# A change to a kernel

A Trainium2 kernel in raw Bass. Each change is traced through the code before it is run; then its result is given, and at the end why.

## The inputs

From the reference program:

~~~python
D_MODEL = 1024
BATCH = 1
SEQ = 128
DEPTH = 2
DEC_BATCH = 1
DEC_SEQ = 256
PAST_LEN = 128
GRID_W = 64
GROUP_W = D_MODEL // 4
HEAD_DIM = 64
MIX_W = 4 * GROUP_W
CONV_W = GROUP_W
MLA_HEADS = GROUP_W // HEAD_DIM
MLA_NOPE = HEAD_DIM
MLA_ROPE = HEAD_DIM // 2
MLA_V = HEAD_DIM
Q_LORA = D_MODEL // 4
KV_LORA = D_MODEL // 8
RET_HEADS = GROUP_W // HEAD_DIM
RET_DK = HEAD_DIM
RET_DV = HEAD_DIM
RET_CHUNK = 64
POOL_WINDOWS = (2, 4, 8, 16)
POOL_GROUPS = 4
POOL_CH = GROUP_W // POOL_GROUPS
PEER_HEADS = 8
PEER_N_KEYS = 128
PEER_EXPERTS = PEER_N_KEYS * PEER_N_KEYS
PEER_TOPK = 16
PEER_QDIM = 128
PEER_HALF = PEER_QDIM // 2
ROPE_BASE = 10000.0
AXIS_PAIRS = MLA_ROPE // 4
Q_BLOCK = 128
TOKEN_BLOCK = 128
EPS = 1e-6
OFF_MLA = 3 * CONV_W
OFF_RET = OFF_MLA + Q_LORA + KV_LORA + MLA_ROPE
OFF_POOL = OFF_RET + 4 * GROUP_W
IN_COLS = OFF_POOL + GROUP_W
kernel_name = 'hybrid_diffusion_prefix_step'
~~~

The reference program's inputs, by name, type and shape:

~~~text
x_prompt: float32 [1, 128, 1024]
x_sample: float32 [1, 256, 1024]
cache_mla_ckv: float32 [1, 2, 128, 128]
cache_mla_krope: float32 [1, 2, 128, 32]
state_ret: float32 [1, 2, 2, 4, 64, 64]
c: float32 [1, 1024]
c_ctx: float32 [1024]
w_mod: float32 [2, 1024, 6144]
b_mod: float32 [2, 6144]
norm1: float32 [2, 1024]
norm2: float32 [2, 1024]
w_in: float32 [2, 1024, 2464]
conv_w: float32 [2, 3, 256]
mla_q_norm: float32 [2, 256]
mla_w_uq: float32 [2, 256, 4, 96]
mla_kv_norm: float32 [2, 128]
mla_w_uk: float32 [2, 128, 4, 64]
mla_w_uv: float32 [2, 128, 4, 64]
ret_decay_logit: float32 [2, 2, 4]
pool_w: float32 [2, 4, 64, 64]
pool_scale: float32 [2, 256]
w_out: float32 [2, 1024, 1024]
peer_w_q: float32 [2, 1024, 1024]
peer_subkeys: float32 [2, 8, 2, 128, 64]
peer_u: float32 [2, 16384, 1024]
peer_v: float32 [2, 16384, 1024]
norm_f: float32 [1024]
~~~

## The kernel

This version passes the check below. Parts that the changes do not touch are left out, as marked.

~~~python
from contextlib import ExitStack
import numpy as np
import concourse.bass as bass
from concourse import mybir
F32 = mybir.dt.float32
U32 = mybir.dt.uint32
ALU = mybir.AluOpType
ACT = mybir.ActivationFunctionType
AX = mybir.AxisListType.X
P = 128
D = 1024
DC = D // P
DEPTH = 2
SEQ = 128
DEC = 256
PAST = 128
GROUP_W = D // 4
HD = 64
HEADS = GROUP_W // HD
ROPE = HD // 2
QK = HD + ROPE
Q_LORA = D // 4
KV_LORA = D // 8
GRID_W = 64
WINDOWS = (2, 4, 8, 16)
EPS = 1e-6
SM_SCALE = float(QK) ** -0.5
K_SCALE = float(HD) ** -0.5
OFF_MLA = 3 * GROUP_W
OFF_RET = OFF_MLA + Q_LORA + KV_LORA + ROPE
OFF_POOL = OFF_RET + 4 * GROUP_W
LAT = Q_LORA + KV_LORA + ROPE
PEER_H = 8
N_KEYS = 128
EXPERTS = N_KEYS * N_KEYS
# ... lines 36 to 54 stand in the diff
M_OF = [0, 1, 1, 2, 3, 3]
XBUF = [0, 1, 2, 0, 1, 2]
PROJ = [[0], [1, 2], [4, 3], [5]]
POS = [0, 0, 1, 1, 0, 1]
SH1, SC1, G1, SH2, SC2, G2 = range(6)
def nk_of(m):
    return 1 if STREAM[m] == 0 else 3
def projection(m):
    ts = PROJ[m]
    got = [("zm", t) for t in ts] + [("wide", m, "conv", t) for t in ts]
    for old, new in (("conv", "mixed"), ("mixed", "qk")):
        for t in ts:
            got += [("turn", m, old, t), ("wide", m, new, t)]
    for t in ts:
        got += [("turn", m, "qk", t), ("rvg", t)]
    return got
PARTS = ["conv", "mixed", "qk"]
TURNED = {"conv": 4, "mixed": 2, "qk": 4}
def staged(m, part, t):
    return (PARTS.index(part) * len(PROJ[m]) + PROJ[m].index(t)) % 4
def beats(stage):
    kind, *a = stage
    if kind == "start":
        return [(1, [("vec",)])]
    if kind in ("logs", "rms"):
        return [(1, [])]
    if kind == "modrow":
        return [(7, [("modrow", *a)])]
    if kind == "modcol":
# ... lines 84 to 174 left out
def shares(pe, dve):
    return min((max(PACE_US, pe + ROW_US * (G - n), dve + DOTS_US + ADD_US * n), n) for n in range(G))
# ... lines 177 to 308 left out
def schedule():
    def beats_of(stages):
        return [(w, (stage, i)) for stage in stages for i, (w, _) in enumerate(beats(stage))]
    def side_by_side(stages, others):
        main, side = [(beats(stage)[i][0], (stage, i)) for stage, i in stages], beats_of(others)
        total, n, at, got = sum(w for w, _ in main), len(side), 0, []
        for w, beat in main:
            got.append(beat)
            at += w
            while side and n - len(side) < n * at / total:
# ... lines 319 to 322 left out
    def along(t, work):
        work = [(loads(stage)[i], (stage, i)) for stage, i in work]
        def deal(level):
            gaps, left = [[] for _ in range(NG)], list(work)
            for i in range(1, NG - TAIL):
                pe = dve = 0.0
                while left:
                    p, v = left[0][0]
                    if gaps[i] and shares(pe + p, dve + v)[0] > level:
# ... lines 332 to 335 left out
        level = shares(0.0, 0.0)[0]
# ... lines 337 to 345 left out
    project_0 = [beat for _, beat in beats_of([("in", 0)])]
    side = [(("mla", 0), 0)] + plain([("logs",), ("decay", 0), ("rms", 1), ("rms", 2), ("keys", 0)])
    order += project_0[:IN_FIRST]
    for k, beat in enumerate(project_0[IN_FIRST:]):
        n = len(project_0) - IN_FIRST
        order += [beat] + side[len(side) * k // n:len(side) * (k + 1) // n]
    order += side_by_side(mixers(0)[1:], mod_stages(0, range(4, 10)) + [("modscale", 0, 2)])
    order += queries(0) + [(("score", 0), 0)] + rows_of(0)
    project = [beat for _, beat in beats_of([("in", 1)])]
    picking = plain([("topk", 0, 0)])
    beside = [beat for _, beat in beats_of([("ln", 1, 1), ("ln", 1, 2)])]
    beside += picking[:GATE_BEAT] + project[:IN_HEAD // 2] + picking[GATE_BEAT:] + project[IN_HEAD // 2:IN_HEAD]
    picking = plain([("topk", 0, 1)])
    n = len(project) - IN_HEAD
    late = []
    for k in range(n):
        late += [project[IN_HEAD + k]] + picking[len(picking) * k // n:len(picking) * (k + 1) // n]
    order += beside
    order += along(0, late + mixers(1) + queries(1) + search(1, 1, 1) + plain(mod_stages(0, range(10, 12)) + [("gatey", 0)]))
    order += along(1, plain([("finish", 0)] + choose(1)[2:] + choose(2) + mod_stages(1, range(12))
                            + [("modscale", 1, 1), ("modscale", 1, 2), ("keys", 1), ("decay", 1), ("gatey", 1)]))
    order += along(2, plain([("finish", 1), ("ln", 1, 4), ("ln", 1, 3), ("in", 2)]) + mixers(2) + queries(2) + search(2, 3, 2)
                   + plain([("gatey", 2)]))
    order += along(3, plain([("finish", 2), ("ln", 1, 5), ("in", 3)]) + mixers(3) + queries(3) + search(3, 4, 1) + plain([("gatey", 3)]))
    order += along(4, plain([("finish", 3)] + choose(4)[2:] + choose(5) + [("gatey", 4)]))
    order += along(5, plain([("finish", 4), ("gatey", 5)]))
    order += [beat for _, beat in beats_of([("finish", 5)])]
    return order
def vector_share():
# ... lines 375 to 384 stand in the diff
    return share
VECTOR_SHARE = vector_share()
def on_vector(n):
    return n % G >= G - VECTOR_SHARE[n // PICKS, n % PICKS // G]
VECTOR_ROWS = [0]
for _n in range(len(M_OF) * PICKS):
    VECTOR_ROWS.append(VECTOR_ROWS[-1] + on_vector(_n))
def vector_rows(n):
    return VECTOR_ROWS[n + 1]
def tensor_rows(n):
    return n + 1 - VECTOR_ROWS[n + 1]
def plan():
    ring, taken = 6, 2
    order = schedule()
    bank, place, blocks, value, total = {}, {}, [], {}, {}
    uses, at, size = [0] * ring, 0, ring
    for what, i, *_ in order:
        if what == "groups":
            if size == ring:
                size, at = ring - taken, 0
            continue
        for key in beats(what)[i][1]:
            bank[key] = (at, uses[at])
            place[key] = len(place)
            uses[at] += 1
            at = (at + 1) % size
        if i == 0:
            blocks += list(weight_blocks(what))
            for name, key in announced(what):
                total[name] = total.get(name, 0) + 1
                value[name, key] = total[name]
    blocks.sort(key=lambda b: place[b[3]])
    return ring, taken, uses, order, bank, blocks, value
def hybrid_step(nc, a, c, outs):
# ... lines 419 to 432 left out
    with ExitStack() as ctx:
        def sb(name, shape, dt=F32):
            return ctx.enter_context(nc.sbuf_tensor(name, shape, dt))
        def sem(name):
            return ctx.enter_context(nc.semaphore(name))
        ident = sb("ident", [P, P])
# ... lines 439 to 488 left out
        at[0] = 0
        s_sb = part(2048)
        cand = part(2048)
        tv = part(256).rearrange("p (n k) -> p n k", k=TOPK)
        ti = part(256).bitcast(U32).rearrange("p (n k) -> p n k", k=TOPK)
        tif = part(256).rearrange("p (n k) -> p n k", k=TOPK)
        cv = part(128).rearrange("p (n k) -> p n k", k=TOPK)
        sel = part(128).bitcast(U32).rearrange("p (n k) -> p n k", k=TOPK)
        sel2 = part(256).bitcast(U32).rearrange("p (q n) -> p q n", q=2)
        self_ = part(256).rearrange("p (q n) -> p q n", q=2)
        e12 = part(256).rearrange("p (q n) -> p q n", q=2)
        assert at[0] <= 6144, at[0]
        rel = s_sb[:, 1024:1024 + 6 * P].rearrange("p (r n) -> p r n", r=2)
        vec_rows = scratch[0:96, 0:2 * P].rearrange("p (r n) -> p r n", r=2)
        qpT = sb("qpT", [P, PEER_H, DEC])
        shared = qpT[:, :, :].rearrange("p h n -> p (h n)")
        probs = shared[:, 0:4 * 384].rearrange("p (h n) -> p h n", h=4)
        by_token = shared.rearrange("p (n c) -> p n c", n=4)
        pT = sb("pT", [P, 2, 384])
        krr = sb("krr", [P, 2, ROPE])
        stat = sb("stat", [P, 64])
        inn = shared[:, 0:4 * DEC].rearrange("p (h i n) -> p h i n", h=2, i=2)
        o_tok = sb("o_tok", [P, 2, GROUP_W])
        state_out = shared[0:HD, 6 * DEC:8 * DEC]
        product = pT[:, :, :].rearrange("p g n -> p (g n)")[:, 0:512]
        query_row = [product, o_tok[:, :, :].rearrange("p i n -> p (i n)")]
        eidx = sb("eidx", [P, 2, PICKS], U32)
        gates = sb("gates", [P, 2, PICKS])
        ubuf = sb("ubuf", [P, U_SLOTS, D])
# ... lines 518 to 524 stand in the diff
        psum = [ctx.enter_context(nc.psum_tensor(f"bank{i}", [P, 512], F32)) for i in range(RING - TAKEN)]
        h2_bank = ctx.enter_context(nc.psum_tensor("h2_bank", [P, TAKEN, 512], F32))
        psum += [h2_bank[:, i, :] for i in range(TAKEN)]
        ysum = ctx.enter_context(nc.psum_tensor("ysum", [P, 2, 512], F32))
        bank_filled = [sem(f"bank_filled{i}") for i in range(RING)]
        bank_free = [sem(f"bank_free{i}") for i in range(RING)]
        cond_padded = sem("cond_padded")
        pair_sum_ready = sem("pair_sum_ready")
        cond_ready = sem("cond_ready")
        abs_logit_ready = sem("abs_logit_ready")
        log1p_ready = sem("log1p_ready")
        decay_log_ready = sem("decay_log_ready")
        mrow_ready = sem("mrow_ready")
        mods_ready = sem("mods_ready")
        rms_ready = sem("rms_ready")
        zm_ready = sem("zm_ready")
        sk_ready = sem("sk_ready")
        decay_arg_ready = sem("decay_arg_ready")
        decay_exp_ready = sem("decay_exp_ready")
        decay_col_ready = sem("decay_col_ready")
        sumsq_ready = sem("sumsq_ready")
        std_ready = sem("std_ready")
        xn_ready = sem("xn_ready")
        hT_ready = sem("hT_ready")
        za_ready = sem("za_ready")
        rqk_ready = sem("rqk_ready")
        zp_ready = sem("zp_ready")
        staged_ready = sem("staged_ready")
        rvg_ready = sem("rvg_ready")
# ... lines 554 to 598 left out
        u_landed = [sem(f"u_landed{i}") for i in range(U_SLOTS)]
        v_landed = [sem(f"v_landed{i}") for i in range(V_SLOTS)]
        u_free = sem("u_free")
        v_free = sem("v_free")
        v_added = sem("v_added")
        gelu_done = sem("gelu_done")
        coef_done = sem("coef_done")
        diag_built = sem("diag_built")
# ... lines 607 to 628 left out
        def mrow(l, j):
            home = vbuf[:, 0, :] if l == 0 and j < 10 else hT[:, 0:4, :].rearrange("p f n -> p (f n)")
            return home[:, 512 * (j % 2):512 * (j % 2) + 512]
        def block_home(n):
            if slot_of[n] < WSLOTS:
                return wring[:, slot_of[n], :, :]
            rows = ubuf[:, 0:4, :] if slot_of[n] == WSLOTS else vbuf[:, 1:5, :]
# ... lines 636 to 671 left out
        QNORM, CONVW, POOLS, BMOD = 48, 52, 64, VC
        block = ctx.enter_context(nc.Block())
        @block.sync
        def _(sp):
# ... lines 676 to 689 left out
            sp.dma_start(ident[:, :], c["ident"]).then_inc(ident_landed, 16)
# ... lines 691 to 716 left out
        def _(pe):
# ... lines 718 to 721 left out
            def start(_):
# ... lines 723 to 726 left out
                pe.transpose(ps[:, 0:VC], vec_rows[0:VC, 0, :], ident[0:VC, 0:VC])
                pe.transpose(ps[:, VC:VC + 96], vec_rows[0:96, 1, :], ident[0:96, 0:96]).then_inc(bank_filled[slot("vec")], 1)
# ... lines 729 to 747 left out
            def keys(l):
# ... lines 749 to 751 left out
                for b in range(2):
                    pe.wait_ge(bank_free[slot("sk", l, b)], use("sk", l, b))
                    ps = psum[slot("sk", l, b)]
                    for i in range(4):
                        h = 4 * b + i
                        mm = pe.transpose(ps[:, P * i:P * i + P], cand[:, P * h:P * h + P], ident[:, :])
                    mm.then_inc(bank_filled[slot("sk", l, b)], 1)
            def ln(which, t):
# ... lines 760 to 762 left out
                for b in range(2):
# ... lines 764 to 766 left out
                    for k in range(4):
                        mm = pe.transpose(ps[:, P * k:P * k + P], xn[:, P * (4 * b + k):P * (4 * b + k) + P], ident[:, :])
                    mm.then_inc(bank_filled[slot(*key)], 1)
                yield
                if which == 2:
                    pe.wait_ge(hT_ready, nth("hT", (which, t)))
                    for b in range(2):
# ... lines 774 to 776 left out
                        for k in range(4):
                            mm = pe.transpose(ps[:, P * k:P * k + P], hT[:, 4 * b + k, cc], ident[:, :])
                        mm.then_inc(bank_filled[slot(*key)], 1)
                    yield
            def project(m):
# ... lines 782 to 791 left out
                for key in projection(m):
# ... lines 793 to 799 left out
                    else:
# ... lines 801 to 804 left out
                        for k in range(TURNED[part]):
                            mm = pe.transpose(ps[:, P * k:P * k + P], by_token[:, staged(m, part, t), P * k:P * k + P], ident[:, :])
                        mm.then_inc(bank_filled[slot(*key)], 1)
                    yield
            def mla(m):
# ... lines 810 to 812 left out
                for t in TILES[m]:
                    i, cc = tok(m, t)
                    if s == 1 and i == 0:
                        pe.wait_ge(bank_free[slot("ctxT", m)], use("ctxT", m))
                        ps = psum[slot("ctxT", m)]
                        pe.transpose(ps[:, 0:P], ctx_ckv[:, :], ident[:, :]).then_inc(bank_filled[slot("ctxT", m)], 1)
# ... lines 819 to 821 left out
                    for k in range(3):
                        mm = pe.transpose(ps[:, P * k:P * k + P], lat[:, i, P * k:P * k + P], ident[:, :])
                    mm.then_inc(bank_filled[slot("latT", t)], 1)
                    yield
                for t in TILES[m]:
# ... lines 827 to 837 left out
                    for h in range(HEADS):
                        mm = pe.transpose(ps[0:QK, P * h:P * h + P], q_tok[:, QK * h:QK * h + QK], ident[:, :])
# ... lines 840 to 843 left out
                for h in range(HEADS):
# ... lines 845 to 847 left out
                    for k in range(nk):
# ... lines 849 to 852 left out
                        mm = pe.matmul(ps[HD:QK, P * k:P * k + P], kr, ident[:, :], start=True, stop=True)
# ... lines 854 to 862 left out
                for t in TILES[m]:
# ... lines 864 to 874 left out
                    for h in range(HEADS):
                        pe.wait_ge(bank_free[slot("pT", t, h)], use("pT", t, h))
                        ps = psum[slot("pT", t, h)]
                        for k in range(nk):
                            mm = pe.transpose(ps[:, P * k:P * k + P], probs[:, h, P * k:P * k + P], ident[:, :])
# ... lines 880 to 890 left out
            def ret(m):
                l, s, nt = LAYER[m], STREAM[m], len(TILES[m])
                T = P * nt
# ... lines 894 to 933 left out
                for t in TILES[m]:
# ... lines 935 to 939 left out
                    for k in range(2):
                        mm = pe.transpose(ps[:, P * k:P * k + P], o_tok[:, i, P * k:P * k + P], ident[:, :])
                    mm.then_inc(bank_filled[slot("yrT", t)], 1)
                    yield
            def pool_(m):
                l, s, nt = LAYER[m], STREAM[m], len(TILES[m])
                T = P * nt
# ... lines 947 to 972 left out
            def gate(which, n, l, s):
                pe.wait_ge(bank_free[slot("modcol", l, 5 if which == 1 else 11)], use("modcol", l, 5 if which == 1 else 11) + 1)
                for b in range(2):
# ... lines 976 to 978 left out
                    for k in range(4):
                        col = modc[:, l, 8 * kind + 4 * b + k, s:s + 1]
                        mm = pe.matmul(ps[:, P * k:P * k + P], col.to_broadcast([P, P]), ident[:, :], start=True, stop=True)
# ... lines 982 to 999 left out
            def query(m):
                T = P * len(TILES[m])
                for t in TILES[m]:
                    pe.wait_ge(hT_ready, nth("hT", (2, t)))
                if len(TILES[m]) == 1:
# ... lines 1005 to 1012 left out
                    for b in range(2):
# ... lines 1014 to 1016 left out
                        for i in range(4):
                            mm = pe.transpose(psum[slot(*key)][:, P * i:P * i + P], query_row[b][:, P * i:P * i + P], ident[:, :])
# ... lines 1019 to 1026 left out
                        ps = psum[slot(*key)]
                        for k in range(DC):
                            mm = pe.matmul(ps[:, 0:T], w[:, k, P * i:P * i + P], hT[:, k, span(TILES[m])], start=(k == 0), stop=(k == DC - 1))
                        mm.then_inc(bank_filled[slot(*key)], 1)
                        yield
            def score(t):
                m = M_OF[t]
                _, cc = tok(m, t)
                pe.wait_ge(sk_ready, nth("sk", LAYER[m]))
                for b in range(4):
                    pe.wait_ge(bank_free[slot("s", t, b)], use("s", t, b))
                    ps = psum[slot("s", t, b)]
                    for i in range(4):
                        h, g = 4 * (b // 2) + i, HD * (b % 2)
                        pe.wait_ge(qp_ready, nth("qp", (m, h)))
                        mm = pe.matmul(ps[:, P * i:P * i + P], qpT[g:g + HD, h, cc], skT[g:g + HD, h, :], start=True, stop=True)
                    mm.then_inc(bank_filled[slot("s", t, b)], 1)
            def gatey(t):
                gate(2, t, LAYER[M_OF[t]], STREAM[M_OF[t]])
                yield
            def groups(t, lo, hi):
                def group(i, first, last):
                    rows = [r for r in range(G) if not on_vector(PICKS * t + G * i + r)]
                    for r in rows:
                        pick = PICKS * t + G * i + r
                        n = tensor_rows(pick)
                        pe.wait_ge(v_landed[pick % V_SLOTS], 16 * (pick // V_SLOTS + 1))
                        pe.wait_ge(diag_built, n)
                        for b in range(2):
# ... lines 1056 to 1069 stand in the diff
                    groups(i, *more)
                    continue
                kind, *n = stage
                if kind == "start":
                    beat_of(i, stage, running, start, *n)
                elif kind == "modrow":
                    beat_of(i, stage, running, modrow, *n)
                elif kind == "modcol":
                    beat_of(i, stage, running, modcol, *n)
                elif kind == "keys":
                    beat_of(i, stage, running, keys, *n)
                elif kind == "ln":
                    beat_of(i, stage, running, ln, *n)
                elif kind == "in":
                    beat_of(i, stage, running, project, *n)
                elif kind == "mla":
                    beat_of(i, stage, running, mla, *n)
                elif kind == "ret":
                    beat_of(i, stage, running, ret, *n)
                elif kind == "pool":
                    beat_of(i, stage, running, pool_, *n)
                elif kind == "out":
                    beat_of(i, stage, running, out, *n)
                elif kind == "q":
                    beat_of(i, stage, running, query, *n)
                elif kind == "score":
                    beat_of(i, stage, running, score, *n)
                elif kind == "gatey":
                    beat_of(i, stage, running, gatey, *n)
        @block.scalar
        def _(act):
            def std(key, *parts):
                act.wait_ge(sumsq_ready, nth("sumsq", key))
                for dst, src, n in parts:
                    ins = act.activation(dst, src, ACT.Sqrt, scale=1.0 / n, bias=EPS)
                ins.then_inc(std_ready, 1)
            def start(_):
                act.wait_ge(bank_filled[slot("vec")], use("vec"))
                act.activation(cols[:, :], psum[slot("vec")][:, 0:VC + 96], ACT.Copy)\
# ... lines 1109 to 1114 left out
            def logs():
                act.wait_ge(abs_logit_ready, nth("abs_logit", 0))
                act.activation(logit[:, 1, :], logit[:, 1, :], ACT.Exp, scale=-1.0).then_inc(act_done, 1)
                act.wait_ge(act_done, 1)
                act.activation(logit[:, 2, :], logit[:, 1, :], ACT.Ln, bias=1.0).then_inc(log1p_ready, 1)
            def modrow(l, j):
# ... lines 1121 to 1125 left out
                act.activation(mrow(l, j), psum[slot("modrow", l, j)][:, :], ACT.Copy)\
# ... lines 1127 to 1129 left out
            def keys(l):
                for b in range(2):
                    act.wait_ge(bank_filled[slot("sk", l, b)], use("sk", l, b))
                    act.activation(skT[:, 4 * b:4 * b + 4, :].rearrange("p h n -> p (h n)"), psum[slot("sk", l, b)][:, 0:512], ACT.Copy)\
# ... lines 1134 to 1136 left out
            def decay_(l):
# ... lines 1138 to 1140 left out
                for r in range(2):
                    for h in range(HEADS):
                        k = 8 * l + 4 * r + h
                        act.activation(dcol[:, r, h, :], pos3[:, r, :], ACT.Exp, scale=log_decay[:, k:k + 1]).then_inc(decay_col_ready, 1)
            def rms(t):
                std(("ln", 1, t), (stat[:, 47 + t:48 + t], stat[:, 2:3], D))
            def ln(which, t):
# ... lines 1148 to 1150 left out
                if early(which, t):
                    act.wait_ge(bank_filled[slot("xnT", 2, 0, 1)], use("xnT", 2, 0, 1))
                    act.wait_ge(rms_ready, nth("rms", t))
                    act.activation(xn[:, :], x[:, XBUF[t], :], ACT.Copy, scale=stat[:, 47 + t:48 + t]).then_inc(xn_ready, 1)
# ... lines 1155 to 1158 left out
                for b in range(2):
# ... lines 1160 to 1162 left out
                    for k in range(4):
                        f = 4 * b + k
                        ins = act.activation(hT[:, f, cc], ps[:, P * k:P * k + P], ACT.Identity,
                                             scale=moda[:, l, which - 1, s, f:f + 1],
# ... lines 1167 to 1172 left out
                if which == 2:
                    for b in range(2):
                        act.wait_ge(bank_filled[slot("h2tok", t, b)], use("h2tok", t, b))
                        act.activation(h2[:, XBUF[t], 512 * b:512 * b + 512], psum[slot("h2tok", t, b)][:, 0:512], ACT.Copy)\
# ... lines 1177 to 1180 left out
            def project(m):
# ... lines 1182 to 1184 left out
                for key in projection(m):
# ... lines 1186 to 1188 left out
                    if kind == "zm":
                        act.activation(zm[:, i, :], ps[:, 0:LAT], ACT.Copy).then_inc(bank_free[slot(*key)], 1)
                        act.wait_ge(bank_free[slot(*key)], use(*key) + 1)
                        act.sem_inc(zm_ready, 1)
                    elif kind == "wide":
                        part = key[2]
                        n = P * TURNED[part]
                        if part == "mixed":
                            act.activation(zp[:, i, :], ps[:, n:512], ACT.Copy)
                        if part == "qk" and STREAM[M_OF[t]] == 0:
                            act.activation(rk[:, :], ps[:, GROUP_W:512], ACT.Copy)
                        act.activation(by_token[:, staged(m, part, t), 0:n], ps[:, 0:n], ACT.Copy).then_inc(bank_free[slot(*key)], 1)
# ... lines 1201 to 1204 left out
                    elif kind == "turn":
# ... lines 1206 to 1208 left out
                        act.activation(dst, ps[:, 0:P * n].rearrange("p (k n) -> p k n", k=n), ACT.Copy).then_inc(bank_free[slot(*key)], 1)
# ... lines 1210 to 1214 left out
                    else:
                        act.activation(rv[:, i, 0, :], ps[:, 0:GROUP_W], ACT.Copy)
# ... lines 1217 to 1220 left out
            def mla(m):
# ... lines 1222 to 1226 left out
                if s == 1:
                    act.wait_ge(picked_ready, nth("picked", (TILES[m][0] - 1, 1)))
                    act.wait_ge(bank_filled[slot("ctxT", m)], use("ctxT", m))
                    act.activation(ckvT[:, 0:P], psum[slot("ctxT", m)][:, 0:P], ACT.Copy)\
# ... lines 1231 to 1233 left out
                for t in TILES[m]:
# ... lines 1235 to 1241 left out
                    for k in range(2):
                        act.activation(qlT[:, k, cc], ps[:, P * k:P * k + P], ACT.Identity,
                                       scale=cols[:, QNORM + 2 * l + k:QNORM + 2 * l + k + 1])
                    k0 = P * (i + nk - len(TILES[m]))
                    act.activation(ckvT[:, k0:k0 + P], ps[:, 2 * P:3 * P], ACT.Copy).then_inc(bank_free[slot("latT", t)], 1)
# ... lines 1247 to 1249 left out
                for t in TILES[m]:
# ... lines 1251 to 1253 left out
                    act.activation(qT[0:QK, :, cc], psum[slot("qT", t)][0:QK, 0:512], ACT.Copy)\
# ... lines 1255 to 1258 left out
                for h in range(HEADS):
                    act.wait_ge(bank_filled[slot("kT", m, h)], use("kT", m, h))
                    act.activation(kT[0:QK, h, 0:P * nk], psum[slot("kT", m, h)][0:QK, 0:P * nk], ACT.Copy)\
# ... lines 1262 to 1265 left out
                for k in range(nk):
                    act.wait_ge(bank_filled[slot("v", m, k)], use("v", m, k))
                    act.activation(vtok[:, k, :], psum[slot("v", m, k)][:, 0:GROUP_W], ACT.Copy)\
# ... lines 1269 to 1272 left out
                for t in TILES[m]:
# ... lines 1274 to 1276 left out
                    for h in range(HEADS):
# ... lines 1278 to 1280 left out
                        act.activation(probs[:, h, 0:P * nk], ps[:, 0:P * nk], ACT.Exp, scale=SM_SCALE,
# ... lines 1282 to 1285 left out
                    for h in range(HEADS):
# ... lines 1287 to 1289 left out
                        act.activation(pT[:, h % 2, 0:P * nk], psum[slot("pT", t, h)][:, 0:P * nk], ACT.Copy)\
# ... lines 1291 to 1293 left out
                        if h % 2:
                            act.wait_ge(bank_filled[slot("o", t, h // 2)], use("o", t, h // 2))
                            act.activation(yT[:, 2 + h // 2, cc], psum[slot("o", t, h // 2)][:, 0:P], ACT.Copy)\
# ... lines 1297 to 1300 left out
            def ret(m):
                for h in range(HEADS + 1):
                    yield
                if STREAM[m] == 0:
# ... lines 1305 to 1308 left out
                    act.activation(state_out[:, :], psum[slot("st", m)][0:HD, 0:512], ACT.Copy)\
# ... lines 1310 to 1315 left out
                for t in TILES[m]:
# ... lines 1317 to 1322 left out
                    act.activation(yT[:, 4:6, cc], ps[:, 0:2 * P].rearrange("p (k n) -> p k n", k=2), ACT.Copy)\
# ... lines 1324 to 1327 left out
            def pool_(m):
                T = P * len(TILES[m])
                l = LAYER[m]
                for b in range(2):
                    act.wait_ge(bank_filled[slot("pl", m, b)], use("pl", m, b))
                    act.activation(pooled[:, b, 0:T], psum[slot("pl", m, b)][:, 0:T], ACT.Copy)\
# ... lines 1334 to 1337 left out
                for b in range(2):
                    act.wait_ge(bank_filled[slot("plo", m, b)], use("plo", m, b))
                    act.activation(yT[:, 6 + b, span(TILES[m])], psum[slot("plo", m, b)][:, 0:T], ACT.Identity, scale=cols[:, POOLS + 2 * l + b:POOLS + 2 * l + b + 1])\
# ... lines 1341 to 1344 left out
            def out(m):
                for b in range(2):
                    act.wait_ge(bank_filled[slot("gate", 1, m, b)], use("gate", 1, m, b))
                    act.activation(gate_row[:, 512 * b:512 * b + 512], psum[slot("gate", 1, m, b)][:, 0:512], ACT.Copy)\
# ... lines 1349 to 1355 left out
            def query(m):
                T = P * len(TILES[m])
                if STREAM[m] == 0:
                    act.wait_ge(state_stored, 16 * (LAYER[m] + 1))
                if len(TILES[m]) == 1:
                    for b in range(2):
                        key = ("qw", m, b)
                        act.wait_ge(bank_filled[slot(*key)], use(*key))
                        act.activation(query_row[b], psum[slot(*key)][:, 0:512], ACT.Copy).then_inc(bank_free[slot(*key)], 1)
# ... lines 1365 to 1367 left out
                    for b in range(2):
                        key = ("qt", m, b)
                        act.wait_ge(bank_filled[slot(*key)], use(*key))
                        act.activation(qpT[:, 4 * b:4 * b + 4, span(TILES[m])], psum[slot(*key)][:, 0:512].rearrange("p (h n) -> p h n", h=4), ACT.Copy)\
# ... lines 1372 to 1376 left out
                for h in range(PEER_H):
                    act.wait_ge(bank_filled[slot("qp", m, h)], use("qp", m, h))
                    act.activation(qpT[:, h, span(TILES[m])], psum[slot("qp", m, h)][:, 0:T], ACT.Copy)\
# ... lines 1380 to 1383 left out
            def score(t):
# ... lines 1385 to 1388 left out
                for b in range(4):
                    act.wait_ge(bank_filled[slot("s", t, b)], use("s", t, b))
                    act.activation(s_sb[:, 512 * b:512 * b + 512], psum[slot("s", t, b)][:, 0:512], ACT.Copy)\
                       .then_inc(bank_free[slot("s", t, b)], 1)
                    act.wait_ge(bank_free[slot("s", t, b)], use("s", t, b) + 1)
                    act.sem_inc(scores_ready, 1)
            def topk(t, g):
                for _ in range(12):
                    yield
                act.wait_ge(gate_arg_ready, nth("gate_arg", (t, g)))
                act.activation(cv[:, 4 * g:4 * g + 4, :], cv[:, 4 * g:4 * g + 4, :], ACT.Exp).then_inc(gate_exp_ready, 1)
                for _ in range(7):
                    yield
            def finish(t):
                yield
                if t >= 3:
                    std(("final", t), (stat[:, 1:2], stat[:, 0:1], D))
                    act.wait_ge(final_ready, nth("final", t))
                    dst = y_prompt[0] if t == 3 else y_sample[0, P * (t - 4):P * (t - 4) + P, :]
                    act.dma_start(dst, xn[:, :]).then_inc(y_stored, 16)
                    yield
            def groups(t, lo, hi):
                def group(i):
                    act.wait_ge(u_free, PICKS * t + G * i + G)
                    act.activation(act_dot[:, :], dot[:, :], ACT.Gelu_apprx_tanh).then_inc(gelu_done, 1)
                    for r in range(G):
                        if r == 0:
                            act.wait_ge(coef_done, i + (NG * t + 1))
                        if on_vector(PICKS * t + G * i + r):
                            continue
# ... lines 1419 to 1425 stand in the diff
                        act.wait_ge(bank_free[RING - TAKEN + b], USES[RING - TAKEN + b] + 1)
                    if t:
                        act.wait_ge(u_free, PICKS * t)
                    for b in range(TAKEN):
                        act.activation(h2_bank[:, b, :], h2[:, XBUF[t], 512 * b:512 * b + 512], ACT.Copy).then_inc(h2_placed, 1)
                for i in range(lo, hi):
                    group(i)
            running = {}
            for stage, i, *more in ORDER:
                if stage == "groups":
                    groups(i, *more)
                    continue
                kind, *n = stage
                if kind == "start":
                    beat_of(i, stage, running, start, *n)
                elif kind == "logs":
                    beat_of(i, stage, running, logs)
                elif kind == "rms":
                    beat_of(i, stage, running, rms, *n)
                elif kind == "modrow":
                    beat_of(i, stage, running, modrow, *n)
                elif kind == "keys":
                    beat_of(i, stage, running, keys, *n)
                elif kind == "decay":
                    beat_of(i, stage, running, decay_, *n)
                elif kind == "ln":
                    beat_of(i, stage, running, ln, *n)
                elif kind == "in":
                    beat_of(i, stage, running, project, *n)
# ... lines 1455 to 1474 left out
        def _(dve):
# ... lines 1476 to 1484 left out
            def start(_):
# ... lines 1486 to 1489 left out
                dve.tensor_reduce(pair_sum[:, :], ident[:, :].rearrange("p (g r) -> p r g", g=4)[:, 0:2, :], AX, ALU.add).then_inc(pair_sum_ready, 1)
# ... lines 1491 to 1517 left out
            def decay_(l):
# ... lines 1519 to 1526 left out
                for h in range(HEADS):
# ... lines 1528 to 1531 left out
                    dve.scalar_tensor_tensor(out=mid, in0=ident[:, :], scalar=K_SCALE, in1=mid, op0=ALU.mult, op1=ALU.add).then_inc(dve_done, counted())
# ... lines 1533 to 1638 left out
            def conv(m):
                T = P * len(TILES[m])
# ... lines 1641 to 1643 left out
                u, acc = xn[:, 0:T], xn[:, 256:256 + T]
                for f in range(2):
# ... lines 1646 to 1650 left out
                    dve.tensor_scalar(acc, u, w(1), None, ALU.mult).then_inc(dve_done, counted())
                    dve.wait_ge(dve_done, steps[0])
                    dve.scalar_tensor_tensor(out=acc[:, 1:T], in0=u[:, 0:T - 1], scalar=w(0), in1=acc[:, 1:T],
                                                  op0=ALU.mult, op1=ALU.add).then_inc(dve_done, counted())
                    dve.wait_ge(dve_done, steps[0])
                    dve.scalar_tensor_tensor(out=acc[:, 0:T - 1], in0=u[:, 1:T], scalar=w(2), in1=acc[:, 0:T - 1],
                                                  op0=ALU.mult, op1=ALU.add).then_inc(dve_done, counted())
                    dve.wait_ge(dve_done, steps[0])
                    ins = dve.tensor_tensor(yT[:, f, span(TILES[m])], acc, za[:, f, span(TILES[m])], ALU.mult)
# ... lines 1660 to 1665 left out
            def ret(m):
                l, s, nt = LAYER[m], STREAM[m], len(TILES[m])
                T = P * nt
# ... lines 1669 to 1775 left out
            def topk(t, g):
# ... lines 1777 to 1792 left out
                top, total = stat[:, 32 + H2 * g:32 + H2 * g + H2], stat[:, 40 + H2 * g:40 + H2 * g + H2]
# ... lines 1794 to 1824 left out
                dve.tensor_reduce(total, cv[:, hs, :], AX, ALU.add).then_inc(dve_done, counted())
                dve.wait_ge(dve_done, steps[0])
                dve.reciprocal(total, total).then_inc(dve_done, counted())
                dve.wait_ge(dve_done, steps[0])
                dve.tensor_tensor(gates[:, t % 2, ns].rearrange("p (h k) -> p h k", h=H2), cv[:, hs, :],
                                      total.unsqueeze(2).to_broadcast([P, H2, TOPK]), ALU.mult).then_inc(dve_done, counted())
                dve.wait_ge(dve_done, steps[0])
                yield
            def finish(t):
                dve.wait_ge(v_free, tensor_rows(PICKS * t + PICKS - 1))
                halves = [slice(512 * b, 512 * b + 512) for b in range(2)]
                for b in range(2):
                    dve.tensor_tensor(acc[:, halves[b]], ysum[:, b, :], acc[:, halves[b]], ALU.add).then_inc(dve_done, counted())
                dve.wait_ge(dve_done, steps[0])
                dve.sem_inc(y_taken, 1)
                for b in range(2):
                    key = ("gate", 2, t, b)
                    dve.wait_ge(bank_filled[slot(*key)], use(*key))
                    dve.tensor_tensor(acc[:, halves[b]], acc[:, halves[b]], psum[slot(*key)][:, 0:512], ALU.mult).then_inc(bank_free[slot(*key)], 1)
                for b in range(2):
                    key = ("gate", 2, t, b)
                    dve.wait_ge(bank_free[slot(*key)], use(*key) + 1)
                    ins = dve.tensor_tensor(x[:, XBUF[t], halves[b]], x[:, XBUF[t], halves[b]], acc[:, halves[b]], ALU.add)
                    if b:
                        ins.then_inc(updated_ready, 1)
                        dve.wait_ge(updated_ready, nth("updated", t))
                    else:
                        ins.then_inc(dve_done, counted())
                        dve.wait_ge(dve_done, steps[0])
                yield
                if t >= 3:
                    if t == 3:
                        dve.wait_ge(normf_landed, 16)
                    else:
                        dve.wait_ge(y_stored, 16 * (t - 3))
                    xt = x[:, XBUF[t], :]
                    dve.tensor_tensor_reduce(xn[:, :], xt, xt, 1.0, 0.0, ALU.mult, ALU.add, stat[:, 0:1]).then_inc(dve_done, counted())
                    dve.wait_ge(dve_done, steps[0])
                    rstd(stat[:, 1:2], ("final", t))
                    dve.scalar_tensor_tensor(out=xn[:, :], in0=xt, scalar=stat[:, 1:2], in1=normf,
                                                 op0=ALU.mult, op1=ALU.mult).then_inc(final_ready, 1)
                    dve.wait_ge(final_ready, nth("final", t))
                    yield
            def groups(t, lo, hi):
                def add_rows(i):
                    for r in range(G):
                        n = PICKS * t + G * i + r
                        if not on_vector(n):
# ... lines 1873 to 1882 stand in the diff
                        n = PICKS * t + G * i + r
# ... lines 1884 to 1900 stand in the diff
                if stage == "groups":
                    groups(i, *more)
                    continue
                kind, *n = stage
                if kind == "start":
                    beat_of(i, stage, running, start, *n)
                elif kind == "logs":
                    beat_of(i, stage, running, logs)
                elif kind == "rms":
                    beat_of(i, stage, running, rms, *n)
                elif kind == "modcol":
                    beat_of(i, stage, running, modcol, *n)
                elif kind == "modscale":
                    beat_of(i, stage, running, modscale, *n)
                elif kind == "decay":
                    beat_of(i, stage, running, decay_, *n)
                elif kind == "ln":
                    beat_of(i, stage, running, ln, *n)
                elif kind == "in":
                    beat_of(i, stage, running, project, *n)
                elif kind == "mla":
                    beat_of(i, stage, running, mla, *n)
                elif kind == "conv":
                    beat_of(i, stage, running, conv, *n)
                elif kind == "ret":
                    beat_of(i, stage, running, ret, *n)
                elif kind == "out":
                    beat_of(i, stage, running, out, *n)
                elif kind == "topk":
                    beat_of(i, stage, running, topk, *n)
                elif kind == "finish":
                    beat_of(i, stage, running, finish, *n)
        @block.gpsimd
        def _(pool):
            def fetch(rows, buf, landed, slots, n):
                t, p = n // PICKS, n % PICKS
                pool.indirect_dma_start(buf[:, n % slots, :], None, rows, bass.IndirectOffsetOnAxis(eidx[:, t % 2, p:p + 1], 0))\
                    .then_inc(landed[n % slots], 16)
            def fetch_u(n):
                if n >= U_SLOTS:
                    pool.wait_ge(u_free, n - U_SLOTS + 1)
                fetch(u_rows, ubuf, u_landed, U_SLOTS, n)
            def fetch_v(n):
                held = n - V_SLOTS
                if held >= 0 and on_vector(held):
                    pool.wait_ge(v_added, vector_rows(held))
                elif held >= 0:
                    pool.wait_ge(v_free, tensor_rows(held))
                fetch(v_rows, vbuf, v_landed, V_SLOTS, n)
            pool.dma_start(kvn[:, :], kv_norm(0)).then_inc(kvn_landed[0], 16)
            pool.wait_ge(w_landed[slot_of[FIRST_BLOCKS - 2]], landed_at[FIRST_BLOCKS - 2])
            for dst, src in SMALL:
                pool.dma_start(dst, src).then_inc(small_landed, 16)
            for dst, src in layer_loads(0):
                pool.dma_start(dst, src).then_inc(layer_landed[0], 16)
            pool.dma_start(keys_home, keys_rows(0)).then_inc(keys_landed[0], 16)
            for i in range(2):
                pool.dma_start(x[:, 1 + i, :], a["x_sample"][0, P * i:P * i + P, :]).then_inc(x_landed[1 + i], 16)
            total = PICKS * len(M_OF)
            for n in range(total):
# ... lines 1961 to 1969 stand in the diff
    u = np.arange(3 * P)[None, :] - P - np.arange(P)[:, None]
    rel = np.stack([np.maximum(u, 0), np.maximum(-u, 0)], 1).astype(f)
    p = np.arange(P)
    fwd = np.stack([p + 1, p + P + 1, P - 1 - p], 1)
    bwd = np.stack([DEC - p, DEC - P - p, p], 1)
    pos3 = np.stack([fwd, bwd], 1).astype(f)
    pairs = ROPE // 4
    inv = (np.float32(10000.0) ** (-np.arange(pairs, dtype=f) / pairs)).astype(f)
    t = np.arange(DEC)
    ar = (t // GRID_W).astype(f)[:, None] * inv
    ac = (t % GRID_W).astype(f)[:, None] * inv
    ang = np.concatenate([ar, ar, ac, ac], -1)
    sign = np.repeat(np.array([-1, 1, -1, 1], f), pairs)
    rope = np.stack([np.cos(ang), np.sin(ang) * sign], 1).astype(f)
    rope = rope.reshape(2, P, 2, ROPE).transpose(1, 0, 2, 3)
    def window(L):
        out = np.zeros((L, 4, L), f)
        q = np.arange(L)
        for g, w in enumerate(WINDOWS):
            lo, hi = np.clip(q - w // 2, 0, L), np.clip(q + w // 2, 0, L)
            k = np.arange(L)[:, None]
            out[:, g, :] = ((k >= lo) & (k < hi)) / (hi - lo).astype(f) - (k == q)
        return out
    ws = window(DEC)
    band = np.stack([window(SEQ), ws[0:P, :, 0:P], ws[P:, :, P:]], 1)
    edge = np.stack([ws[P:, :, P - 8:P], ws[0:P, :, P:P + 8]], 1)
    return {"ident": np.eye(P, dtype=f), "iota16": np.arange(TOPK, dtype=f), "rel": rel, "pos3": pos3,
            "rope": np.ascontiguousarray(rope), "band": band, "edge": edge}
# ... lines 1998 to 2021 left out
~~~

## The check

Each version is built for the chip and then run in the instruction-level simulator with its race detector on. The run must end, and the outputs must be finite and agree with the reference within bounds. A version can fail by a data race, a semaphore race, a deadlock, NaN or inf, wrong values, a read of memory that it has not written, or a refusal by the build. The simulator fills memory that was never written with NaN and refuses most reads of bytes that still belong to an earlier tile.

## Change 1, to the kernel above

~~~diff
--- before.py
+++ after.py
@@ -36,19 +36,20 @@
 TOPK = 16
 PICKS = PEER_H * TOPK
 LOWEST = -3.0e38
-G = 4
-U_SLOTS = G + 2
-V_SLOTS = G + 2
+G = 2
+LAG = 2
+U_SLOTS = 6
+V_SLOTS = 6
 NG = PICKS // G
 DIAGS = 4
-TAIL = 2
+TAIL = 4
 IN_HEAD = 4
 GATE_BEAT = 11
 IN_FIRST = 1
 FIRST_BLOCKS = 5
-ROW_US, ADD_US, DOTS_US = 2.1, 1.3, 5.4
+ROW_US, ADD_US, DOTS_US = 2.1, 1.3, 2.7
 HANDOVER_US = 0.5
-PACE_US = 9.6
+PACE_US = 4.8
 TILES = [[0], [1, 2], [3], [4, 5]]
 STREAM = [0, 1, 0, 1]
 LAYER = [0, 0, 1, 1]
@@ -375,10 +376,11 @@
     share, pe, dve = {}, 0.0, 0.0
     for what, i, *more in schedule():
         if what == "groups":
-            if more[0]:
-                share[i, more[0] - 1] = shares(pe, dve)[1]
+            if more[0] >= LAG:
+                share[i, more[0] - LAG] = shares(pe, dve)[1]
             if more[1] == NG:
-                share[i, more[0]] = 1
+                for k in range(NG - LAG, NG):
+                    share[i, k] = 1
             pe = dve = 0.0
         else:
             pe, dve = pe + loads(what)[i][0], dve + loads(what)[i][1]
@@ -518,7 +520,7 @@
         vbuf = sb("vbuf", [P, V_SLOTS, D])
         dot = sb("dot", [P, G])
         act_dot = sb("act_dot", [P, G])
-        coef = sb("coef", [P, 2, G])
+        coef = sb("coef", [P, LAG + 1, G])
         diag = sb("diag", [P, DIAGS, P])
         acc = sb("acc", [P, D])
         logit = acc[:, 0:48].rearrange("p (n k) -> p n k", n=3)
@@ -1056,14 +1058,15 @@
                             mm = pe.matmul(ysum[:, b, :], diag[:, (n - 1) % DIAGS, :], vbuf[:, pick % V_SLOTS, 512 * b:512 * b + 512],
                                            start=first and r == rows[0], stop=last and r == rows[-1], skip_group_check=True)
                         mm.then_inc(v_free, 1)
-                if lo <= 1 < hi:
+                if lo <= LAG < hi:
                     if t:
                         pe.wait_ge(y_taken, nth("y_taken", t - 1))
                     group(0, True, False)
-                for i in range(max(lo - 1, 1), hi - 1):
+                for i in range(max(lo - LAG, 1), hi - LAG):
                     group(i, False, False)
                 if hi == NG:
-                    group(NG - 1, False, True)
+                    for i in range(NG - LAG, NG):
+                        group(i, False, i == NG - 1)
             running = {}
             for stage, i, *more in ORDER:
                 if stage == "groups":
@@ -1419,7 +1422,7 @@
                         n = tensor_rows(PICKS * t + G * i + r)
                         if n > DIAGS:
                             act.wait_ge(v_free, n - DIAGS)
-                        act.activation(diag[:, (n - 1) % DIAGS, :], ident[:, :], ACT.Copy, scale=coef[:, i % 2, r:r + 1]).then_inc(diag_built, 1)
+                        act.activation(diag[:, (n - 1) % DIAGS, :], ident[:, :], ACT.Copy, scale=coef[:, i % (LAG + 1), r:r + 1]).then_inc(diag_built, 1)
                 if lo == 0:
                     for b in range(TAKEN):
                         act.wait_ge(h2_ready, nth("h2", (t, b)))
@@ -1873,10 +1876,10 @@
                             continue
                         dve.wait_ge(v_landed[n % V_SLOTS], 16 * (n // V_SLOTS + 1))
                         if vector_rows(n) - 1 == (vector_rows(PICKS * t - 1) if t else 0):
-                            dve.tensor_scalar(acc[:, :], vbuf[:, n % V_SLOTS, :], coef[:, i % 2, r:r + 1], None, ALU.mult).then_inc(v_added, 1)
+                            dve.tensor_scalar(acc[:, :], vbuf[:, n % V_SLOTS, :], coef[:, i % (LAG + 1), r:r + 1], None, ALU.mult).then_inc(v_added, 1)
                         else:
                             dve.wait_ge(v_added, vector_rows(n) - 1)
-                            dve.scalar_tensor_tensor(out=acc[:, :], in0=vbuf[:, n % V_SLOTS, :], scalar=coef[:, i % 2, r:r + 1], in1=acc[:, :],
+                            dve.scalar_tensor_tensor(out=acc[:, :], in0=vbuf[:, n % V_SLOTS, :], scalar=coef[:, i % (LAG + 1), r:r + 1], in1=acc[:, :],
                                                      op0=ALU.mult, op1=ALU.add).then_inc(v_added, 1)
                 def group(i):
                     for r in range(G):
@@ -1884,17 +1887,18 @@
                         dve.wait_ge(u_landed[n % U_SLOTS], 16 * (n // U_SLOTS + 1))
                         dve.tensor_tensor_reduce(ubuf[:, n % U_SLOTS, :], ubuf[:, n % U_SLOTS, :], h2_bank[:, :, :].rearrange("p b n -> p (b n)"), 1.0, 0.0, ALU.mult, ALU.add,
                                                  dot[:, r:r + 1]).then_inc(u_free, 1)
-                    if i:
-                        add_rows(i - 1)
+                    if i >= LAG:
+                        add_rows(i - LAG)
                     dve.wait_ge(gelu_done, NG * t + i + 1)
-                    dve.tensor_tensor(coef[:, i % 2, :], act_dot[:, :], gates[:, t % 2, G * i:G * i + G], ALU.mult).then_inc(coef_done, 1)
+                    dve.tensor_tensor(coef[:, i % (LAG + 1), :], act_dot[:, :], gates[:, t % 2, G * i:G * i + G], ALU.mult).then_inc(coef_done, 1)
                     dve.wait_ge(coef_done, NG * t + i + 1)
                 if lo == 0:
                     dve.wait_ge(h2_placed, TAKEN * (t + 1))
                 for i in range(lo, hi):
                     group(i)
                 if hi == NG:
-                    add_rows(NG - 1)
+                    for i in range(NG - LAG, NG):
+                        add_rows(i)
                     dve.wait_ge(v_added, vector_rows(PICKS * t + PICKS - 1))
             running = {}
             for stage, i, *more in ORDER:
@@ -1961,9 +1965,9 @@
                 if n % (PICKS // 2) == 0:
                     pool.wait_ge(picked_ready, nth("picked", (n // PICKS, n % PICKS // (PICKS // 2))))
                 fetch_u(n)
-                if n >= G:
-                    fetch_v(n - G)
-            for n in range(total - G, total):
+                if n >= G * LAG:
+                    fetch_v(n - G * LAG)
+            for n in range(total - G * LAG, total):
                 fetch_v(n)
 def shape_constants():
     f = np.float32
~~~

### Trace

1. The hunks in order.
 - Constants: `G` 4→2, new `LAG = 2`, slots written as a literal 6 (as before), so `NG` 32→64, `TAIL` 4, `DOTS_US` and `PACE_US` halved.
 - `vector_share`: keys shift by `LAG`, and the last two groups get share 1.
 - `coef` becomes `[P, 3, 2]`.
 - PE `groups`: group i-2 runs in segment i, and the last segment also runs 62 and 63.
 - ACT diag scale, DVE `add_rows` scalars and the coef write: index `i % 3`.
 - DVE `group`: `add_rows(i - 2)`, with 62 and 63 added at the end.
 - Pool: `fetch_v(n - 4)` and a tail of the last 4.

2. Space and shapes. `coef` goes from 8 to 6 floats per partition, and `dot` and `act_dot` shrink. `ubuf` and `vbuf` keep six slots, so `ubuf[:, 0:4, :]`, `vbuf[:, 1:5, :]` and `vbuf[:, 0, :]` still fit. Operand kinds are unchanged. No new build demand appears.

3. Does `VECTOR_SHARE` have every key? Old code set `more[0] - 1` per segment and `more[0]` at the end. For on_vector to find all 32 keys, segments had to be one group long. Now lo=2 gives key 0, lo=3 key 1, lo=63 key 61, then 62 and 63 from the loop. All 64 are present. `shares` draws n from `range(G)`, so 0 or 1; row 0 always stays on TensorE and `rows[0]`, `rows[-1]` exist. Groups 62 and 63 have a vector row, so `acc` gets at least one.

4. PE loop by hand.
 - Segment (0,1): `lo <= 2 < hi` false, range(1,-1) empty. Segment (1,2): range(1,0) empty.
 - Segment (2,3): group 0 with start; range(1,1) empty. Segment (3,4): range(1,2) gives 1. Segment (32,33): 30.
 - Segment (63,64): range(61,62) gives 61, then 62, then 63 with stop.
 Each group runs once, in order, so `n = tensor_rows(pick)` matches `diag_built` and `v_free`. Only the first tensor row starts each ysum bank, so no later clearing of bits loses a sum.

5. DVE loop. Segments 0 and 1 add nothing; segment 2 adds group 0; segment 63 adds 61; then 62 and 63. `v_added` counts rise in row order, matching `dve.wait_ge(v_added, vector_rows(n) - 1)`. The test for the first vector row of a tile does not depend on the lag.

6. Is coef overwritten too early? Group i writes slot i%3, last holding group i-3 within a tile. `add_rows(i - 3)` ran in segment i-1, and ACT's diags of i-3 precede gelu i-1 on its queue. At a tile border 64 is not a multiple of 3: group 63 has slot 0, and the next tile's group 0 writes slot 0 too. DVE's reader is closed by `dve.wait_ge(v_added, vector_rows(PICKS * t + PICKS - 1))`. ACT's reader, the diag of group 63, is issued before the next tile's gelu, and the DVE write waits `gelu_done >= NG*(t+1)+1`. The Trainium skill page on TensorE calls ACT a strict FIFO. The order through gelu_done is the ordering the slot reuse rests on; here the distance is shorter, but the same-queue argument covers it. Slot 1 last held group 61, farther away.

7. dot and act_dot. Gelu i waits `u_free` at 128t+2i+2. Both dots of group i follow DVE's wait on `coef_done` for i-1, so act_dot is consumed before gelu i writes it. DVE waits `gelu_done` before the next group rewrites dot. Both hold.

8. Pool versus slots. At n: fetch_u(n) waits `u_free >= n-5`; fetch_v(n-4) waits the release of n-10.
 - n=10: u waits 5, v(6) waits row 0. Row 0 is group 0, consumed by PE in segment 2.
 - DVE segment i needs u(2i+1), which lies behind fetch_v(2i-4), holding row 2i-10 of group i-5, used in segment i-3.
 - add_rows(i-2) needs v(2i-3), fetched at n=2i+1 and holding row 2i-9, again group i-5.
 - End of tile: groups 62 and 63 need v(124..127), fetched at n=128..131, behind `picked_ready` for the next tile's first half and `u_free >= 126`. All 128 dots are done before those adds, and gaps end at 59, so the picks are issued earlier. The final four come from `range(total - 4, total)`: 764..767, with no gap or repeat.

9. Does the second half of picks arrive in time? n=128t+64 waits picked (t,1), needed in segment 32, which follows gap 32. `deal` puts at least one beat in each gap through `if gaps[i] and ...`.
 - along(1): finish 0, then topk(1,1); one plus about 20 beats, so at latest near gap 21. along(4) is one beat more.
 - along(0): `late` mixes about 12 projection beats (16 keys less `IN_HEAD`) with about 20 picking beats, 32 in all, so even one per gap ends by gap 32.
 The sum is tight only in that worst case; the many beats of mixers and queries behind it force several per gap. The loads and part of deal are left out, so the exact gap cannot be formed.

10. Diag ring. With share 0, group i has n=2i+1 and 2i+2, so ACT waits `v_free` up to 2i-2, the last row of group i-2. PE runs that group in segment i, needing only diags of i-2 and V rows 2i-4, 2i-3. Is there a cycle? PE's gap i work needs ACT's gap i work, which ACT issues before its group i. DVE reaches coef i after gelu i, which waits only for the diags of i-1 and so PE's segment i-1. No cycle. With share 1 the wait reaches back four groups, looser still. Crossing a tile: ACT group 0 waits group 62, group 1 waits group 63, both run in PE's last segment. ACT group 2 waits PE group 0 of the new tile, which waits `y_taken`.

11. finish and acc. finish(t) heads the work of the next tile, so its first beat is in gap 1. It waits `v_free` for all TensorE rows of tile t, reads ysum and acc, and increments y_taken. PE group 0 is now in segment 2, DVE `add_rows(0)` also; both after gap 1. acc is not overwritten before it is read. ysum is guarded by `pe.wait_ge(y_taken, ...)`, which now tests `lo <= LAG < hi`, true at the segment that starts group 0.

12. gates and eidx by t%2. The slice `G * i:G * i + G` covers 0..127 over 64 groups. Late V fetches of tile t at n=128(t+1).. read eidx slot t%2; its rewrite by topk(t+2) comes only after finish(t), which waited all TensorE rows, the vector rows having been waited for in `add_rows`. This closes.

13. Weighing. Indices, counts and slot reuse agree. The riskiest access is the coef slot 0 write at a tile border, closed by the `gelu_done` wait and the `v_added` wait. What remains is the unseen part of `along` and the timing of picks in tile 0; a hang there would be the likeliest failure. The forecast is a pass.

Verdict before the run: it passes the check (chance of passing: 84 in 100).

### Result

The version passed the check. It also gave the right result on a Trainium2 chip.

## Why change 1 passed

A near version failed with a data race:

~~~text
RaceCondition: Single-core race (core 0)
WRITE(coef) without proper synchronization with prior op READ(coef) which is DVE instruction #205, but this WRITE is only synchronized with DVE instructions through #204.
Prior Instruction I-9390 : DVE TensorScalarPtr wait:S[v_landed1]>=16 out=[dt.float32@acc_set:[[1024, 128], [1, 1024]]] in=[dt.float32@vbuf_set+1024:[[6144, 128], [1, 1024]], dt.float32@coef_set+1:[[4, 128], [1, 1]]] op0=AluOpType.mult reverse0=False op1=AluOpType.bypass reverse1=False apply_transpose=False is_tensor_scalar_addr=False is_scalar_tensor_tensor=False is_tensor_tensor_scan=False negate_second_output=False  update:S[v_added]++1
[cut]
~~~

From that version to this one:

~~~diff
--- before.py
+++ after.py
@@ -521,5 +521,5 @@
         dot = sb("dot", [P, G])
         act_dot = sb("act_dot", [P, G])
-        coef = sb("coef", [P, 2, G])
+        coef = sb("coef", [P, LAG + 1, G])
         diag = sb("diag", [P, DIAGS, P])
         acc = sb("acc", [P, D])
@@ -1423,5 +1423,5 @@
                         if n > DIAGS:
                             act.wait_ge(v_free, n - DIAGS)
-                        act.activation(diag[:, (n - 1) % DIAGS, :], ident[:, :], ACT.Copy, scale=coef[:, i % 2, r:r + 1]).then_inc(diag_built, 1)
+                        act.activation(diag[:, (n - 1) % DIAGS, :], ident[:, :], ACT.Copy, scale=coef[:, i % (LAG + 1), r:r + 1]).then_inc(diag_built, 1)
                 if lo == 0:
                     for b in range(TAKEN):
@@ -1877,8 +1877,8 @@
                         dve.wait_ge(v_landed[n % V_SLOTS], 16 * (n // V_SLOTS + 1))
                         if vector_rows(n) - 1 == (vector_rows(PICKS * t - 1) if t else 0):
-                            dve.tensor_scalar(acc[:, :], vbuf[:, n % V_SLOTS, :], coef[:, i % 2, r:r + 1], None, ALU.mult).then_inc(v_added, 1)
+                            dve.tensor_scalar(acc[:, :], vbuf[:, n % V_SLOTS, :], coef[:, i % (LAG + 1), r:r + 1], None, ALU.mult).then_inc(v_added, 1)
                         else:
                             dve.wait_ge(v_added, vector_rows(n) - 1)
-                            dve.scalar_tensor_tensor(out=acc[:, :], in0=vbuf[:, n % V_SLOTS, :], scalar=coef[:, i % 2, r:r + 1], in1=acc[:, :],
+                            dve.scalar_tensor_tensor(out=acc[:, :], in0=vbuf[:, n % V_SLOTS, :], scalar=coef[:, i % (LAG + 1), r:r + 1], in1=acc[:, :],
                                                      op0=ALU.mult, op1=ALU.add).then_inc(v_added, 1)
                 def group(i):
@@ -1891,5 +1891,5 @@
                         add_rows(i - LAG)
                     dve.wait_ge(gelu_done, NG * t + i + 1)
-                    dve.tensor_tensor(coef[:, i % 2, :], act_dot[:, :], gates[:, t % 2, G * i:G * i + G], ALU.mult).then_inc(coef_done, 1)
+                    dve.tensor_tensor(coef[:, i % (LAG + 1), :], act_dot[:, :], gates[:, t % 2, G * i:G * i + G], ALU.mult).then_inc(coef_done, 1)
                     dve.wait_ge(coef_done, NG * t + i + 1)
                 if lo == 0:
~~~

The easiest break is reuse of `coef`. In segment i, DVE runs the dots of group i, then `add_rows(i - LAG)`, then waits on `gelu_done` and writes `coef`. Gelu i waits only for `u_free`, which the dots raise, so through that wait the write is ordered behind DVE instructions up to the last dot. `add_rows(i - 2)` is issued after that dot.

With two slots, (i-2)%2 equals i%2, so the write hits the slot just read. The near run reports this: the READ is #205 and the write is "only synchronized with DVE instructions through #204". The read's operands, `vbuf_set+1024`, `coef_set+1` and `v_landed1`>=16, fit row 1 of group 0. The write is cut off, so it is likely the coef write of group 2, with #204 its second dot.

With `coef[:, i % (LAG + 1), ...]` the write of group i reuses the slot of group i-3. Its DVE readers stand in segment i-1, before the dots of group i, so `u_free` to gelu to `dve.wait_ge(gelu_done, NG * t + i + 1)` covers them. ACT's diag reads of i-3 precede gelu i on its queue. At a tile's end, the wait for `v_added` at `vector_rows(PICKS * t + PICKS - 1)` covers DVE's readers.

The deciding rule, that a synchronized DVE instruction covers those before it but none after, comes from the message; the order of lines comes from the code.

The trace in hindsight. The forecast was right. Step 6 decided it, but for the DVE reader inside a tile it gave only "ran in segment i-1", which is issue order; it did not name the chain from the dots of group i through `u_free` and gelu.

Step 10 is false at "ACT group 0 waits group 62": groups 62 and 63 have one tensor row each, so with N rows so far, rows N+1 and N+2 wait for N-3 and N-2, which reaches at most group 61. Its "waits only for the diags of i-1" omits `act.wait_ge(u_free, ...)`. Neither changes the absence of a cycle.

Steps 9 and 11 rested on left-out parts of `along` and `choose`, step 3 on one-group segments. The pass settles for this build that no pick arrives too late to finish and that no key is missing.

To carry over. When a consumer is delayed by more groups in a software pipeline, check for each ring it reads whether the wait before the overwrite covers the last reader itself or a compute instruction its engine issued after it, not merely one issued before it.
